# A change to a kernel

A Trainium2 kernel in raw Bass. Each change is traced through the code before it is run; then its result is given, and at the end why.

## The inputs

From the reference program:

~~~python
D_MODEL = 1024
BATCH = 1
SEQ = 1024
DEPTH = 1
HEAD_DIM = 64
N_HEADS = 8
N_KV_HEADS = 2
GQA_GROUP = N_HEADS // N_KV_HEADS
ATTN_WIDTH = N_HEADS * HEAD_DIM
KV_WIDTH = N_KV_HEADS * HEAD_DIM
POOL_WIDTH = D_MODEL // 2
POOL_WINDOWS = (2, 4, 8, 16)
N_POOL_GROUPS = len(POOL_WINDOWS)
POOL_GROUP_DIM = POOL_WIDTH // N_POOL_GROUPS
MAX_POOL_WINDOW = max(POOL_WINDOWS)
IN_WIDTH = ATTN_WIDTH + 2 * KV_WIDTH + POOL_WIDTH
MIX_WIDTH = ATTN_WIDTH + POOL_WIDTH
WINDOW = 128
BLOCK = 128
ROT_DIM = HEAD_DIM // 4
ROPE_THETA = 500000.0
D_FF = 4 * D_MODEL
N_MOD = 6
EPS = 1e-6
MAX_START = 1024
kernel_name = "hybrid_swa_sink_pool_adaln_block"
_drawn_inputs = setup_inputs
def setup_inputs(seed: int = 0) -> dict:
    key = jax.random.key(seed)
    ks = jax.random.split(key, 20)
    f32 = jnp.float32
    nrm = lambda k, shape, s: jax.random.normal(k, shape, f32) * s
    x = nrm(ks[0], (BATCH, SEQ, D_MODEL), 1.0)
    c = nrm(ks[1], (BATCH, D_MODEL), 1.0)
    start = jax.random.randint(ks[2], (BATCH, 1), 0, MAX_START, dtype=jnp.int32)
    positions = (start + jnp.arange(SEQ, dtype=jnp.int32)[None, :]).astype(jnp.int32)
    return {
        "x": x,
        "c": c,
        "positions": positions,
        "w_ada": nrm(ks[3], (DEPTH, D_MODEL, N_MOD * D_MODEL), 0.5 * D_MODEL ** -0.5),
        "b_ada": nrm(ks[4], (DEPTH, N_MOD * D_MODEL), 0.01),
        "norm1_g": 1.0 + nrm(ks[5], (DEPTH, D_MODEL), 0.05),
        "w_in": nrm(ks[6], (DEPTH, D_MODEL, IN_WIDTH), D_MODEL ** -0.5),
        "q_norm_g": 1.0 + nrm(ks[7], (DEPTH, HEAD_DIM), 0.05),
        "k_norm_g": 1.0 + nrm(ks[8], (DEPTH, HEAD_DIM), 0.05),
        "attn_sinks": nrm(ks[9], (DEPTH, N_HEADS), 0.5),
        "pool_w": nrm(ks[10], (DEPTH, N_POOL_GROUPS, POOL_GROUP_DIM, POOL_GROUP_DIM), POOL_GROUP_DIM ** -0.5),
        "pool_scale": 1.0 + nrm(ks[11], (DEPTH, POOL_WIDTH), 0.1),
        "w_o": nrm(ks[12], (DEPTH, MIX_WIDTH, D_MODEL), MIX_WIDTH ** -0.5),
        "norm2_g": 1.0 + nrm(ks[13], (DEPTH, D_MODEL), 0.05),
        "w_mlp_in": nrm(ks[14], (DEPTH, D_MODEL, D_FF), D_MODEL ** -0.5),
        "w_mlp_out": nrm(ks[15], (DEPTH, D_FF, D_MODEL), D_FF ** -0.5),
    }
def setup_inputs(seed=0):
    import zlib
    import numpy as np
    out = dict(_drawn_inputs(seed))
    spreads = {}
    factors = {'b_ada': 3.505,
     'norm1_g': 5.162,
     'q_norm_g': 8.0,
     'k_norm_g': 8.0,
     'attn_sinks': 200.0,
     'pool_scale': 2.726,
     'norm2_g': 7.256}
    for name, (base, spread) in spreads.items():
        noise = np.random.default_rng([zlib.crc32(name.encode()), seed]).standard_normal(out[name].shape)
        drawn = base * np.exp(spread * noise) if base else spread * noise
        out[name] = __import__('jax').numpy.asarray(drawn.astype(out[name].dtype))
    for name, factor in factors.items():
        out[name] = (out[name] * factor).astype(out[name].dtype)
    return out
~~~

## The kernel

This version passes the check below. Parts that the changes do not touch are left out, as marked.

~~~python
from contextlib import ExitStack
import concourse.bass as bass
import numpy as np
from concourse import mybir
P = 128
F32 = mybir.dt.float32
F32R = mybir.dt.float32r
BF16 = mybir.dt.bfloat16
I32 = mybir.dt.int32
ALU = mybir.AluOpType
ACT = mybir.ActivationFunctionType
AX_X = mybir.AxisListType.X
# ... lines 13 to 17 left out
EPS = 1e-6
# ... lines 19 to 21 left out
SH1, SC1, G1, SH2, SC2, G2 = range(6)
# ... lines 23 to 29 left out
    shape = list(a.shape)
    shape[axis] = n
    return a.to_broadcast(shape)
def build(nc, x, c, positions, w_ada, b_ada, norm1_g, w_in, q_norm_g, k_norm_g, attn_sinks,
          pool_w, pool_scale, w_o, norm2_g, w_mlp_in, w_mlp_out, out):
    S, D = x.shape[1], x.shape[2]
# ... lines 36 to 42 left out
    G = NH // NKV
    NP = pool_w.shape[1]
    NT = S // P
    KD = D // P
    NB = FF // FB
    NF = FB // P
# ... lines 49 to 59 left out
    with ExitStack() as ctx:
        def sem(name):
            return ctx.enter_context(nc.semaphore(name))
        def sb(name, shape, dt=F32):
            return ctx.enter_context(nc.sbuf_tensor(name, shape, dt))
        ident = sb("ident", [P, P])
        identr = sb("identr", [P, P], F32R)
        ones = sb("ones", [P, P])
        small = sb("small", [P, 256])
        cols = sb("cols", [P, 72])
        a1, b1, a2, b2 = (small[:, 8 * j:8 * j + 8] for j in range(4))
        silu = small[:, 32:40]
        ctmp = small[:, 40:48]
        ssx = small[:, 48:56]
        rx = small[:, 56:64]
# ... lines 75 to 86 left out
        mhalf = small[:, 164:174]
        slots = sb("slots", [P, NT, D])
        raw = sb("raw", [P, RING, 1024])
        acc = sb("acc", [P, D])
        with ExitStack() as mix_ctx:
            def mb(name, shape, dt=F32):
                return mix_ctx.enter_context(nc.sbuf_tensor(name, shape, dt))
            wih = mb("w_in_hi", [P, KD, IN], F32R)
            wil = mb("w_in_lo", [P, KD, IN], F32R)
            xh = mb("xh", [P, 2, D])
# ... lines 97 to 105 left out
            pTh = mb("pT_hi", [P, 2, G, P], F32R)
            pTl = mb("pT_lo", [P, 2, G, P], F32R)
# ... lines 108 to 117 left out
        with ExitStack() as out_ctx:
            def ob(name, shape, dt=F32):
                return out_ctx.enter_context(nc.sbuf_tensor(name, shape, dt))
            woh = ob("w_o_hi", [P, KD, D], F32R)
            wol = ob("w_o_lo", [P, KD, D], F32R)
            g1b = ob("g1_rows", [P, D])
            mTh = ob("mixT_hi", [P, KD, P], F32R)
            mTl = ob("mixT_lo", [P, KD, P], F32R)
            hx = ob("hx", [P, D])
        with ExitStack() as mlp_ctx:
            def lb(name, shape, dt=F32):
                return mlp_ctx.enter_context(nc.sbuf_tensor(name, shape, dt))
# ... lines 130 to 139 left out
        h2T = sb("h2T", [P, NT, 2, KD, P], F32R)
        junk2 = sb("junk2", [P, D], BF16)
        g2b = sb("g2_rows", [P, D])
        psum = ctx.enter_context(nc.psum_tensor("psum", [P, 8, 512], F32))
        def bank(j):
            return psum[:, j, :]
        def banks(j):
            return psum[:, j:j + 2, :].rearrange("p b n -> p (b n)")
# ... lines 148 to 164 left out
        adaln_jobs = ("sh2", "sc2", "g1", "g2")
# ... lines 166 to 175 left out
        c_in, params_in = sem("c_in"), sem("params_in")
# ... lines 177 to 181 left out
        exp_c = sem("exp_c")
# ... lines 183 to 187 left out
        mask_ready = sem("mask_ready")
        mod_summed = sem("mod_summed")
# ... lines 190 to 195 stand in the diff
        wo_hi, wo_lo_pool, wo_lo_dve = sem("wo_hi"), sem("wo_lo_pool"), sem("wo_lo_dve")
        x_squared, x_root, x_scaled = sem("x_squared"), sem("x_root"), sem("x_scaled")
        x_turned = sem("x_turned")
        h_made, h_hi, h_lo = sem("h_made"), sem("h_hi"), sem("h_lo")
        u_done, u_kept = sem("u_done"), sem("u_kept")
        band_done, pooled_kept, pout_done, pout_kept = sem("band_done"), sem("pooled_kept"), sem("pout_done"), sem("pout_kept")
        q_done, kv_done = sem("q_done"), sem("kv_done")
        q_squared, kv_squared, qk_sums, qk_root = sem("q_squared"), sem("kv_squared"), sem("qk_sums"), sem("qk_root")
        q_normed, k_normed, qk_gained, qk_roped = sem("q_normed"), sem("k_normed"), sem("qk_gained"), sem("qk_roped")
        qk_hi, qk_lo = sem("qk_hi"), sem("qk_lo")
        v_hi, v_lo = sem("v_hi"), sem("v_lo")
        q_turned, k_turned, qT_kept, kT_kept = sem("q_turned"), sem("k_turned"), sem("qT_kept"), sem("kT_kept")
        scored, max_ready, exped, den_ready, normed = (sem("scored"), sem("max_ready"), sem("exped"),
                                                       sem("den_ready"), sem("normed"))
        p_turned, pT_hi, pT_lo, pv_done, attn_kept = (sem("p_turned"), sem("pT_hi_ready"), sem("pT_lo_ready"),
# ... lines 211 to 213 left out
        x2_gated = sem("x2_gated")
        x2_ready, x2_squared, x2_root, x2_scaled = sem("x2_ready"), sem("x2_squared"), sem("x2_root"), sem("x2_scaled")
        x2_turned, h2_made, h2_hi, h2_lo = sem("x2_turned"), sem("h2_made"), sem("h2_hi"), sem("h2_lo")
# ... lines 217 to 223 left out
        class Chain:
            def __init__(self, eng, s, base=0):
                self.eng, self.s, self.n, self.base = eng, s, 0, base
            def step(self, ins):
                ins.then_inc(self.s, 1)
                self.n += 1
            def wait(self):
                self.eng.wait_ge(self.s, self.base + self.n)
        def landed(eng, piece):
            n = place[piece]
            buf, use, _ = buffer_of(n)
            eng.wait_ge(raw_in[buf], 16 * use)
            return piece_at(n)
        def freed(eng, n):
            before = buffer_of(n)[2]
            if before < 0:
# ... lines 240 to 246 stand in the diff
                eng.wait_ge(x2_ready, k + 1)
            elif kind == "wo":
                eng.wait_ge(wo_lo_dve if k % 2 else wo_lo_pool, k // 2 + 1)
# ... lines 250 to 277 left out
        cin = small[:, 192:200]
        acc_sc = q2[:, :, :, :].rearrange("p h a d -> p (h a d)")
# ... lines 280 to 282 left out
        def _(sp):
            def load(n):
                kind, k = stream[n]
# ... lines 286 to 312 left out
            for i in range(NT):
                sp.wait_ge(added, 16 * (NB - 1) + 2 * i + 2)
                sp.dma_start(out_rows[i * P:(i + 1) * P, :], slots[:, i, :]).then_inc(out_done, 16)
            sp.wait_ge(out_done, 16 * NT)
# ... lines 317 to 322 stand in the diff
            act.dma_start(posi[64:72, :], positions[0].rearrange("(j p) -> j p", p=P)).then_inc(params_in, 16)
            act.dma_start(scale_row, pool_scale.to_broadcast([P, PW])).then_inc(params_in, 16)
            act.dma_start(poolw[:, :, :], pool_w[0].rearrange("g c d -> c g d")).then_inc(params_in, 16)
# ... lines 326 to 333 stand in the diff
                    act.wait_ge(x_squared, t)
                nc.scalar.activation(junk, xh[:, t % 2, :], ACT.Square,
                                     accum_out=ssx[:, t:t + 1]).then_inc(x_squared, 1)
            def scale_x(t):
                act.wait_ge(x_root, t + 1)
                nc.scalar.activation(xh[:, t % 2, :], xh[:, t % 2, :], ACT.Copy,
                                     scale=rx[:, t:t + 1]).then_inc(x_scaled, 1)
# ... lines 341 to 368 left out
                                 ACT.Sin).then_inc(trig_ready, 1)
            def hi_pT(i, kv):
# ... lines 371 to 379 stand in the diff
                dst = slots[:, i, :].rearrange("p (m q) -> p m q", q=P)
                for e in range(2):
                    r = slice(64 * e, 64 * e + 64)
                    ins = nc.scalar.copy(dst[r, 2 * kv:2 * kv + 2, :], o[r, :, e, :])
                ins.then_inc(attn_kept, 1)
# ... lines 385 to 400 left out
            def keep_pout(i):
                act.wait_ge(pout_done, i + 1)
                nc.scalar.copy(slots[:, i, D - PW:D], bank(7)).then_inc(pout_kept, 1)
# ... lines 404 to 408 left out
            def hi_wo(k):
                a = landed(act, ("wo", k))
                nc.scalar.copy(woh[:, k, :], a).then_inc(wo_hi, 1)
            for t in range(NT):
# ... lines 413 to 415 left out
                    hi_qk(t - 1)
                act.wait_ge(u_done, t + 1)
# ... lines 418 to 430 stand in the diff
                if t >= 1:
                    act.wait_ge(q_turned, t)
                sq = q2[:, :, :, :].rearrange("p h a d -> p (h a d)")
                nc.scalar.activation(sq[:, 0:AW], bank(6), ACT.Square).then_inc(q_squared, 1)
# ... lines 435 to 437 left out
                nc.scalar.activation(sq[:, AW:AW + KVW], psum[:, 3, 0:KVW], ACT.Square).then_inc(kv_squared, 1)
                if t >= 4:
                    act.wait_ge(pv_done, 2 * (t - 2))
                nc.scalar.copy(vv[:, t % 4, :, 0, :, :],
# ... lines 442 to 457 stand in the diff
                else:
                    act.wait_ge(pout_kept, i + 1)
                if i >= 1:
# ... lines 461 to 472 stand in the diff
                nc.scalar.activation(hx[:, :], slots[:, i, :], ACT.Copy, scale=r2[:, i:i + 1]).then_inc(x2_scaled, 1)
            def hi_h2(i, h):
# ... lines 475 to 514 stand in the diff
                    nc.scalar.copy(w1h[:, 4 * j:4 * j + 4, :], raw[:, j, :].rearrange("p (k n) -> p k n", k=4)).then_inc(w1_hi, 1)
# ... lines 516 to 531 left out
            def relu_slot_free(eng, b, u):
                if isinstance(b, int) and 2 * NF * b + u - 2 < 0:
                    return
                eng.wait_ge(act_sq, 2 * NF * b + u - 1)
# ... lines 536 to 541 stand in the diff
                hi_h2(i - 1, 1)
# ... lines 543 to 549 stand in the diff
            mlp_block(0, False)
# ... lines 551 to 554 left out
        def _(dve):
            own_d = Chain(dve, own["dve"])
# ... lines 557 to 565 left out
            def add_piece(target_acc, piece, k, done):
                a = landed(dve, piece)
                if k == 0:
                    v.tensor_scalar(target_acc, a, silu[:, 0:1], None, ALU.mult).then_inc(done, 1)
                else:
                    v.scalar_tensor_tensor(out=target_acc, in0=a, scalar=silu[:, k:k + 1], in1=target_acc,
                                           op0=ALU.mult, op1=ALU.add).then_inc(done, 1)
            def angles():
# ... lines 574 to 593 left out
                own_d.wait()
                v.tensor_scalar(a1_, a3, -1.0, float(np.pi / 2), ALU.mult, ALU.add).then_inc(angles_ready, 1)
            for n in range(2 * KD):
                if n >= 1:
# ... lines 598 to 605 stand in the diff
                    own_d.step(v.tensor_scalar(nsink, sink, -1.0, None, ALU.mult))
                    v.tensor_tensor(poolw[:, :, :].rearrange("p g d -> p (g d)"),
                                    poolw[:, :, :].rearrange("p g d -> p (g d)"), scale_row, ALU.mult).then_inc(poolw_ready, 1)
                if n == KD + 2:
                    dve.wait_ge(rows_turned, 1)
# ... lines 611 to 625 stand in the diff
            def lo_h(t):
# ... lines 627 to 634 left out
            for k in range(KD):
                a = landed(dve, ("wqkv", k))
# ... lines 637 to 647 stand in the diff
                g = slice(kv * G, kv * G + G)
                own_d.step(v.tensor_reduce(mx[:, g], banks(4).rearrange("p (h n) -> p h n", h=G)[:, :, 0:w], AX_X, ALU.max))
                own_d.wait()
                own_d.step(v.scalar_tensor_tensor(out=negm[:, g], in0=mx[:, g], scalar=-SCALE, in1=nsink[:, g],
# ... lines 652 to 654 left out
            def dens(i, kv):
                g = slice(kv * G, kv * G + G)
                dve.wait_ge(exped, 2 * i + kv + 1)
                own_d.step(v.tensor_tensor(den[:, g], den[:, g], es[:, g], ALU.add))
                own_d.wait()
                if i >= 1:
                    dve.wait_ge(normed, 2 * (i - 1) + kv + 1)
                v.reciprocal(rden[:, g], den[:, g]).then_inc(den_ready, 1)
            def lo_qk(i):
                dve.wait_ge(qk_hi, i + 1)
                v.tensor_tensor(q2[:, :, 1, :].bitcast(F32R), qkn[:, 0:NH, :], q2[:, :, 0, :], ALU.subtract)
                for e in range(NKV):
                    ins = v.tensor_tensor(k2[:, e, 1, :, :].bitcast(F32R), bcast(qkn[:, NH + e, :], 1, 2),
                                          k2[:, e, 0, :, :], ALU.subtract)
                ins.then_inc(qk_lo, 1)
            def keep_kT(i):
# ... lines 671 to 673 left out
                v.tensor_copy(kT[:, :, :, i % 2, :],
                              bank(3).rearrange("p (g a n) -> p g a n", g=NKV, a=2)).then_inc(kT_kept, 1)
            def lo_wo(k):
# ... lines 677 to 685 stand in the diff
                    dens(t - 2, 0)
                    maxes(t - 2, 1)
                if t >= 1:
# ... lines 689 to 703 stand in the diff
                                                     scalar=cols[:, 8 * G1 + k:8 * G1 + k + 1],
                                                     in1=acc[:, k * P:(k + 1) * P], op0=ALU.mult, op1=ALU.add)
                    ins.then_inc(gate_biased, 1)
                if t in (2, 4):
                    dst, m = (b2, SH2) if t == 2 else (a2, SC2)
# ... lines 709 to 721 left out
                v.tensor_reduce(ssq, q2[:, :, :, :].rearrange("p h a d -> p (h a d)")[:, 0:AW + KVW]
                                .rearrange("p (h d) -> p h d", d=HEAD_DIM), AX_X, ALU.add).then_inc(qk_sums, 1)
                if t + 1 < NT:
# ... lines 725 to 730 stand in the diff
                v.tensor_tensor(qkn[:, 0:NH, :], bank(6).rearrange("p (h d) -> p h d", d=HEAD_DIM),
                                bcast(rq[:, 0:NH], 2, HEAD_DIM), ALU.mult).then_inc(q_normed, 1)
                dve.wait_ge(v_hi, t + 1)
                v.tensor_tensor(qkn[:, NH:NHN, :], psum[:, 3, 0:KVW].rearrange("p (h d) -> p h d", d=HEAD_DIM),
                                bcast(rq[:, NH:NHN], 2, HEAD_DIM), ALU.mult).then_inc(k_normed, 1)
                v.tensor_tensor(vv[:, t % 4, :, 1, :, :],
# ... lines 737 to 743 stand in the diff
                                slots[:, i, 512 * h:512 * h + 512].rearrange("p (k n) -> p k n", n=P),
                                mTh[:, 4 * h:4 * h + 4, :].bitcast(F32), ALU.subtract).then_inc(mix_lo, 1)
            def make_h2(i, h):
                dve.wait_ge(x2_turned, 2 * i + h + 1)
                for j in range(4):
                    k = 4 * h + j
                    ins = v.tensor_scalar(hx[:, k * P:(k + 1) * P], bank(3)[:, j * P:(j + 1) * P],
                                          a2[:, k:k + 1], b2[:, k:k + 1], ALU.mult, ALU.add)
# ... lines 752 to 758 stand in the diff
            def add_g2(k):
                if k == 0:
                    dve.wait_ge(mod_turned, 4)
                else:
# ... lines 763 to 802 stand in the diff
                    lo_mix(i + 1, 0)
                make_h2(i - 1, 0)
                if i + 1 < NT:
                    lo_mix(i + 1, 1)
# ... lines 807 to 809 left out
            for k in range(KD):
                dve.wait_ge(job_summed, 32)
                ins = v.scalar_tensor_tensor(out=acc[:, k * P:(k + 1) * P], in0=ident[:, :],
# ... lines 813 to 819 left out
            def mlp_block(b):
                for u in range(2 * NF):
# ... lines 822 to 825 left out
                    cut = slice((u // NF) * 512, (u // NF) * 512 + 512)
# ... lines 827 to 835 left out
        def _(pool):
            own_p = Chain(pool, own["pool"])
# ... lines 838 to 844 left out
            own_p.step(g.tensor_copy(identr[:, :], ident[:, :]))
            def lo_wu(j):
                a = landed(pool, ("wu", j))
# ... lines 848 to 863 stand in the diff
            own_p.step(g.affine_select(out=m[:, 0:P], in_=m[:, 0:P], compare_op=ALU.is_gt, fill=MASKED, base=0,
                                       pattern=[[1, P]], channel_multiplier=-1))
            own_p.step(g.affine_select(out=m[:, P:2 * P], in_=m[:, P:2 * P], compare_op=ALU.is_ge, fill=MASKED, base=0,
# ... lines 867 to 895 left out
            pool.wait_ge(own["pool"], own_p.n)
            g.tensor_copy(small[:, 201:202], small[:, 164:165]).then_inc(consts_made, 1)
            def normalise(i, kv):
                pool.wait_ge(den_ready, 2 * i + kv + 1)
# ... lines 900 to 907 stand in the diff
                                ALU.subtract).then_inc(wo_lo_pool, 1)
# ... lines 909 to 921 stand in the diff
                own_p.wait()
# ... lines 923 to 931 left out
                if t == 0:
                    pool.wait_ge(band_done, 1)
                    for i, w in enumerate(POOL_WINDOWS):
                        own_p.step(g.memset(bandc[:, i, 0:w], 1.0 / w))
                        own_p.wait()
                        band_of(i, bandc[:, i, 0:w], 0)
                        if i + 1 < NP:
# ... lines 939 to 968 stand in the diff
                for j in range(2):
                    pool.wait_ge(w1_hi, 2 * b + j + 1)
                    g.tensor_tensor(w1l[:, 4 * j:4 * j + 4, :], raw[:, j, :].rearrange("p (k n) -> p k n", k=4),
                                    w1h[:, 4 * j:4 * j + 4, :].bitcast(F32), ALU.subtract).then_inc(w1_lo, 1)
            def prepare_w2(b, use):
                for j in range(2):
                    pool.wait_ge(raw_in[2 + j], 16 * use)
                    g.tensor_tensor(raw[:, 2 + j, :], raw[:, 2 + j, :], g2b[:, :], ALU.mult).then_inc(w2_gated, 1)
                for j in range(2):
                    pool.wait_ge(w2_hi, 2 * b + j + 1)
# ... lines 979 to 985 stand in the diff
            with pool.Fori(1, NB - 1) as b:
# ... lines 987 to 990 left out
        def _(pe):
            mm = nc.tensor.matmul
            def tr(o, i, rows_=P):
                return nc.tensor.transpose(o, i, ident[0:rows_, 0:rows_])
            def three(o, wh, wl, ah, al, first, last):
                mm(o, wh, ah, start=first, stop=False)
                mm(o, wh, al, start=False, stop=False)
                return mm(o, wl, ah, start=False, stop=last)
# ... lines 999 to 1008 stand in the diff
                for k in range(KD):
# ... lines 1010 to 1017 left out
            def turn_p(i, kv):
                pe.wait_ge(normed, 2 * i + kv + 1)
                if kv:
                    pe.wait_ge(pT_lo, 2 * i + 1)
                else:
                    pe.wait_ge(exped, 2 * i + 2)
                for blk in range(1 if i == 0 else 2):
                    for h in range(G):
                        ins = tr(psum[:, 4 + blk, h * P:(h + 1) * P], pr[:, kv, h, blk * P:(blk + 1) * P])
                ins.then_inc(p_turned, 1)
# ... lines 1028 to 1058 left out
            def pool_out(i):
                if i == 0:
                    pe.wait_ge(poolw_ready, 1)
                pe.wait_ge(pooled_kept, i + 1)
                for j in range(NP):
                    ins = mm(psum[:, 7, j * P:(j + 1) * P], poolw[:, j, :], pooledT[:, j * P:(j + 1) * P],
                             start=True, stop=True)
                ins.then_inc(pout_done, 1)
# ... lines 1067 to 1092 left out
            turn_x(0)
            pe.wait_ge(params_in, 16 * 9)
# ... lines 1095 to 1104 stand in the diff
                    score(t - 2, 1)
                if t >= 1:
                    pool_out(t - 1)
# ... lines 1108 to 1112 left out
                if t >= 1:
                    pe.wait_ge(q_normed, t)
                project(bank(6), 0, AW, t).then_inc(q_done, 1)
# ... lines 1116 to 1123 stand in the diff
                if t >= 1:
                    pe.wait_ge(kT_kept, t)
                project(psum[:, 3, 0:2 * KVW], AW, QKV, t).then_inc(kv_done, 1)
# ... lines 1127 to 1134 left out
                if t >= 1:
                    pe.wait_ge(qT_kept, t)
                    pe.wait_ge(kT_kept, t)
                    if t == 1:
# ... lines 1139 to 1152 stand in the diff
                    pe.wait_ge(mix_lo, 2 * i + k // 4 + 1)
                for n in range(2):
                    ins = three(bank(pair + n), mTh[:, k, :], mTl[:, k, :], woh[:, k, 512 * n:512 * n + 512],
                                wol[:, k, 512 * n:512 * n + 512], k == 0, k == KD - 1)
                if k % 4 == 3:
                    ins.then_inc(wo_used, 1)
            def project_out_half(i, h):
                for k in range(4 * h, 4 * h + 4):
                    project_out(i, k)
            def turn_x2(i, h):
                if h == 0:
                    pe.wait_ge(x2_scaled, i + 1)
                if i == 0 and h == 0:
                    pe.wait_ge(kT_kept, NT)
                else:
                    pe.wait_ge(h2_made, 2 * i + h)
                for j in range(4):
# ... lines 1170 to 1212 stand in the diff
                turn_x2(i - 1, 0)
                project_out(i, 6)
                project_out(i, 7)
                turn_x2(i - 1, 1)
            def mlp_block(b, first):
                for u in range(2 * NF):
                    f, n = u % NF, u // NF
                    if first:
                        if u == 0:
                            pe.wait_ge(attn_kept, 2 * NT)
                            pe.wait_ge(h2_lo, NT)
                        if u == 1:
# ... lines 1225 to 1231 stand in the diff
                        if u == 3:
                            pe.wait_ge(h2_made, 2 * NT)
# ... lines 1234 to 1243 left out
                for n in range(2 * NT):
                    i, half = n // 2, n % 2
                    cut = slice(512 * half, 512 * half + 512)
# ... lines 1247 to 1266 left out
def kernel(**inputs):
# ... lines 1268 to 1275 left out
    shape = inputs["x"].shape
# ... lines 1277 to 1280 left out
~~~

## The check

Each version is built for the chip and then run in the instruction-level simulator with its race detector on. The run must end, and the outputs must be finite and agree with the reference within bounds. A version can fail by a data race, a semaphore race, a deadlock, NaN or inf, wrong values, a read of memory that it has not written, or a refusal by the build. The simulator fills memory that was never written with NaN and refuses most reads of bytes that still belong to an earlier tile.

## Change 1, to the kernel above

~~~diff
--- before.py
+++ after.py
@@ -190,6 +190,7 @@
         job_summed = sem("job_summed")
         gate_biased = sem("gate_biased")
         mod_turned = sem("mod_turned")
+        sc1_turned = sem("sc1_turned")
         mod_taken = sem("mod_taken")
         wu_hi, wu_lo = sem("wu_hi"), sem("wu_lo")
         wqkv_hi, wqkv_lo = sem("wqkv_hi"), sem("wqkv_lo")
@@ -240,7 +241,7 @@
                 return
             kind, k = stream[before]
             if kind in ("sh1", "sc1"):
-                eng.wait_ge(mod_summed, k + 1 + (KD if kind == "sc1" else 0))
+                eng.wait_ge(mod_summed, k + 1 + (KD if kind == "sc1" else 0) + (kind == "sc1" and k == KD - 1))
             elif kind in adaln_jobs:
                 eng.wait_ge(job_summed, KD * adaln_jobs.index(kind) + k + 1)
             elif kind == "x":
@@ -317,6 +318,8 @@
         @block.scalar
         def _(act):
             own_a = Chain(act, own["act"])
+            act.wait_ge(c_in, 16)
+            nc.scalar.activation(ctmp, cin, ACT.Exp, scale=-1.0).then_inc(exp_c, 1)
             act.dma_start(rows[0:48, :], b_ada[0].rearrange("(j p) -> j p", p=P)).then_inc(params_in, 16)
             act.dma_start(rows[48:56, :], norm1_g[0].rearrange("(j p) -> j p", p=P)).then_inc(params_in, 16)
             act.dma_start(rows[56:64, :], norm2_g[0].rearrange("(j p) -> j p", p=P)).then_inc(params_in, 16)
@@ -326,8 +329,6 @@
             act.dma_start(gqk[:, 0, :], q_norm_g.to_broadcast([P, HEAD_DIM])).then_inc(params_in, 16)
             act.dma_start(gqk[:, 1, :], k_norm_g.to_broadcast([P, HEAD_DIM])).then_inc(params_in, 16)
             act.dma_start(sink, attn_sinks.to_broadcast([P, NH])).then_inc(params_in, 16)
-            act.wait_ge(c_in, 16)
-            nc.scalar.activation(ctmp, cin, ACT.Exp, scale=-1.0).then_inc(exp_c, 1)
             def square_x(t):
                 act.wait_ge(x_in[t % 2], 16 * (t // 2 + 1))
                 if t >= 1:
@@ -371,9 +372,8 @@
                 act.wait_ge(p_turned, 2 * i + kv + 1)
                 if 2 * i + kv >= 1:
                     act.wait_ge(pv_done, 2 * i + kv)
-                nb = 1 if i == 0 else 2
-                nc.scalar.copy(pTh[:, 0:nb, :, :].rearrange("p b h q -> p b (h q)"),
-                               psum[:, 4:4 + nb, :]).then_inc(pT_hi, 1)
+                for blk in range(1 if i == 0 else 2):
+                    nc.scalar.copy(pTh[:, blk, :, :].rearrange("p h q -> p (h q)"), bank(4 + blk)).then_inc(pT_hi, 1)
             def keep_attn(i, kv):
                 act.wait_ge(pv_done, 2 * i + kv + 1)
                 o = bank(0).rearrange("p (m e q) -> p m e q", e=2, q=P)
@@ -418,13 +418,16 @@
                 if t >= 2:
                     act.wait_ge(band_done, t)
                 nc.scalar.copy(usb[:, t % 2, :], bank(0)).then_inc(u_kept, 1)
+                if t + 1 < NT:
+                    if t >= 1:
+                        act.wait_ge(pout_done, t)
+                    square_x(t + 1)
                 if t >= 2:
                     exps(t - 2, 1)
+                if t + 1 < NT:
+                    scale_x(t + 1)
                 if t >= 1:
                     keep_pout(t - 1)
-                if t + 1 < NT:
-                    square_x(t + 1)
-                    scale_x(t + 1)
                 if t >= 1:
                     keep_qT(t - 1)
                 act.wait_ge(q_done, t + 1)
@@ -442,16 +445,19 @@
                                bcast(psum[:, 3, KVW:2 * KVW].rearrange("p (g d) -> p g d", g=NKV), 2, 2)).then_inc(v_hi, 1)
                 if t + 1 < NT:
                     hi_h(t + 1)
+                if t == NT - 1:
+                    hi_wo(0)
                 if t >= 2:
                     keep_attn(t - 2, 0)
                     hi_pT(t - 2, 1)
+                if t == NT - 1:
+                    hi_wo(1)
                 act.wait_ge(band_done, t + 1)
                 act.wait_ge(x_squared, min(t + 2, NT))
                 nc.scalar.copy(pooledT[:, :], bank(7)).then_inc(pooled_kept, 1)
                 if t >= 2:
                     keep_attn(t - 2, 1)
-            for k in range(4):
-                hi_wo(k)
+            hi_wo(2)
             def hi_mix(i, h):
                 if h == 0:
                     act.wait_ge(attn_kept, 2 * i + 2)
@@ -461,12 +467,13 @@
                     act.wait_ge(wo_used, 2 * (i - 1) + h + 1)
                 nc.scalar.copy(mTh[:, 4 * h:4 * h + 4, :],
                                slots[:, i, 512 * h:512 * h + 512].rearrange("p (k n) -> p k n", n=P)).then_inc(mix_hi, 1)
-            def norm_x2(i):
+            def square_x2(i):
                 act.wait_ge(x2_ready, i + 1)
                 if i >= 1:
                     act.wait_ge(x2_squared, i)
                 nc.scalar.activation(junk2[:, :], slots[:, i, :], ACT.Square,
                                      accum_out=ss2[:, i:i + 1]).then_inc(x2_squared, 1)
+            def scale_x2(i):
                 act.wait_ge(x2_root, i + 1)
                 if i >= 1:
                     act.wait_ge(h2_lo, 2 * i)
@@ -475,40 +482,43 @@
                 act.wait_ge(h2_made, 2 * i + h + 1)
                 nc.scalar.copy(h2T[:, i, 0, 4 * h:4 * h + 4, :],
                                hx[:, 512 * h:512 * h + 512].rearrange("p (k n) -> p k n", n=P)).then_inc(h2_hi, 1)
+            hi_mix(0, 0)
+            keep_pout(NT - 1)
             exps(NT - 2, 0)
             hi_qk(NT - 1)
+            hi_wo(3)
+            hi_mix(0, 1)
             exps(NT - 2, 1)
-            keep_pout(NT - 1)
             keep_qT(NT - 1)
             hi_wo(4)
             hi_wo(5)
-            hi_pT(NT - 2, 0)
-            hi_mix(0, 0)
-            hi_mix(0, 1)
             hi_wo(6)
             hi_wo(7)
+            hi_pT(NT - 2, 0)
+            hi_mix(1, 0)
+            hi_mix(1, 1)
             keep_attn(NT - 2, 0)
-            hi_mix(1, 0)
             hi_pT(NT - 2, 1)
+            square_x2(0)
+            scale_x2(0)
+            hi_mix(2, 0)
             keep_attn(NT - 2, 1)
-            hi_mix(1, 1)
             exps(NT - 1, 0)
-            norm_x2(0)
-            hi_mix(2, 0)
+            hi_mix(2, 1)
+            hi_h2(0, 0)
             exps(NT - 1, 1)
-            hi_h2(0, 0)
-            hi_mix(2, 1)
             hi_h2(0, 1)
+            square_x2(1)
+            scale_x2(1)
             hi_pT(NT - 1, 0)
-            norm_x2(1)
             hi_mix(3, 0)
+            hi_mix(3, 1)
             keep_attn(NT - 1, 0)
             hi_h2(1, 0)
             hi_pT(NT - 1, 1)
-            hi_mix(3, 1)
+            square_x2(2)
             hi_h2(1, 1)
-            keep_attn(NT - 1, 1)
-            norm_x2(2)
+            scale_x2(2)
             def hi_w1(b, use):
                 for j in range(2):
                     act.wait_ge(raw_in[j], 16 * use)
@@ -536,6 +546,8 @@
             for i in range(3, NT):
                 if i + 1 < NT:
                     hi_mix(i + 1, 0)
+                if i == 3:
+                    keep_attn(NT - 1, 1)
                 hi_h2(i - 1, 0)
                 if i + 1 < NT:
                     hi_mix(i + 1, 1)
@@ -543,7 +555,8 @@
                 if i == NT - 1:
                     act.wait_ge(wo_used, 2 * NT - 1)
                     hi_w1(0, MLP_USE + 1)
-                norm_x2(i)
+                square_x2(i)
+                scale_x2(i)
             hi_h2(NT - 1, 0)
             hi_h2(NT - 1, 1)
             act.wait_ge(wo_used, 2 * NT)
@@ -598,8 +611,14 @@
                     dve.wait_ge(mod_summed, n)
                 if n < KD:
                     add_piece(acc[:, :], ("sh1", n), n, mod_summed)
+                elif n < 2 * KD - 1:
+                    add_piece(acc_sc, ("sc1", n - KD), n - KD, mod_summed)
                 else:
-                    add_piece(acc_sc, ("sc1", n - KD), n - KD, mod_summed)
+                    a = landed(dve, ("sc1", KD - 1))
+                    for h in range(2):
+                        cut = slice(512 * h, 512 * h + 512)
+                        v.scalar_tensor_tensor(out=acc_sc[:, cut], in0=a[:, cut], scalar=silu[:, KD - 1:KD],
+                                               in1=acc_sc[:, cut], op0=ALU.mult, op1=ALU.add).then_inc(mod_summed, 1)
                 if n == KD:
                     dve.wait_ge(params_in, 16 * 9)
                     v.tensor_copy(rows[64:72, :], posi[64:72, :]).then_inc(posf_ready, 1)
@@ -611,15 +630,23 @@
                     v.tensor_copy(cols[:, :], psum[:, 4, 0:72]).then_inc(cols_ready, 1)
             dve.wait_ge(cols_ready, 1)
             dve.wait_ge(mod_turned, 1)
-            own_d.step(v.tensor_tensor(b1, psum[:, 0, 0:KD], cols[:, 8 * SH1:8 * SH1 + 8], ALU.add))
-            v.tensor_tensor(a1, psum[:, 0, KD:2 * KD], cols[:, 8 * SC1:8 * SC1 + 8], ALU.add).then_inc(mod_taken, 1)
+            v.tensor_tensor(b1, psum[:, 0, 0:KD], cols[:, 8 * SH1:8 * SH1 + 8], ALU.add).then_inc(mod_taken, 1)
             dve.wait_ge(mod_taken, 1)
-            own_d.step(v.scalar_tensor_tensor(out=a1, in0=a1, scalar=1.0, in1=cols[:, 48:56], op0=ALU.add, op1=ALU.mult))
-            own_d.wait()
+            def scale_1(h):
+                c4 = slice(4 * h, 4 * h + 4)
+                dve.wait_ge(sc1_turned, h + 1)
+                own_d.step(v.tensor_tensor(a1[:, c4], psum[:, 1 + h, 0:4],
+                                           cols[:, 8 * SC1 + 4 * h:8 * SC1 + 4 * h + 4], ALU.add))
+                own_d.wait()
+                own_d.step(v.scalar_tensor_tensor(out=a1[:, c4], in0=a1[:, c4], scalar=1.0,
+                                                  in1=cols[:, 48 + 4 * h:52 + 4 * h], op0=ALU.add, op1=ALU.mult))
+                own_d.wait()
             def make_h(t):
                 dve.wait_ge(x_turned, t + 1)
                 for k in range(KD):
-                    ins = v.tensor_scalar(xh[:, t % 2, k * P:(k + 1) * P], banks(1)[:, k * P:(k + 1) * P],
+                    if t == 0 and k % 4 == 0:
+                        scale_1(k // 4)
+                    ins = v.tensor_scalar(xh[:, t % 2, k * P:(k + 1) * P], banks(6 if t == 0 else 1)[:, k * P:(k + 1) * P],
                                           a1[:, k:k + 1], b1[:, k:k + 1], ALU.mult, ALU.add)
                     if k % 4 == 3:
                         ins.then_inc(h_made, 1)
@@ -637,11 +664,12 @@
                 dve.wait_ge(wqkv_hi, k + 1)
                 v.tensor_tensor(wil[:, k, 0:QKV], a[:, 0:QKV], wih[:, k, 0:QKV].bitcast(F32), ALU.subtract).then_inc(wqkv_lo, 1)
             def lo_pT(i, kv):
-                dve.wait_ge(pT_hi, 2 * i + kv + 1)
                 nb = 1 if i == 0 else 2
-                v.tensor_tensor(pTl[:, 0:nb, :, :].rearrange("p b h q -> p b (h q)"), psum[:, 4:4 + nb, :],
-                                pTh[:, 0:nb, :, :].rearrange("p b h q -> p b (h q)").bitcast(F32),
-                                ALU.subtract).then_inc(pT_lo, 1)
+                for blk in range(nb):
+                    dve.wait_ge(pT_hi, kv + 1 if i == 0 else 2 * (2 * i + kv) - 2 + blk + 1)
+                    ins = v.tensor_tensor(pTl[:, blk, :, :].rearrange("p h q -> p (h q)"), bank(4 + blk),
+                                          pTh[:, blk, :, :].rearrange("p h q -> p (h q)").bitcast(F32), ALU.subtract)
+                ins.then_inc(pT_lo, 1)
             def maxes(i, kv):
                 dve.wait_ge(scored, 2 * i + kv + 1)
                 w = P if i == 0 else 2 * P
@@ -677,9 +705,19 @@
                 dve.wait_ge(wo_hi, k + 1)
                 v.tensor_tensor(wol[:, k, :], piece_at(place[("wo", k)]), woh[:, k, :].bitcast(F32),
                                 ALU.subtract).then_inc(wo_lo_dve, 1)
+            def add_job_pieces(pieces):
+                for n in pieces:
+                    if n >= 1:
+                        dve.wait_ge(job_summed, n)
+                    if n in (8, 16):
+                        dve.wait_ge(mod_turned, n // 8 + 1)
+                    add_piece(acc[:, :], (adaln_jobs[n // 8], n % 8), n % 8, job_summed)
+            early_pieces = ([], range(4, 6), [], range(10, 12), range(14, 16), range(18, 20), range(22, 24), [])
+            late_pieces = (range(0, 4), range(6, 8), range(8, 10), range(12, 14), range(16, 18), range(20, 22), [], [])
             for t in range(NT):
                 if t >= 2:
                     maxes(t - 2, 0)
+                add_job_pieces(early_pieces[t])
                 if t >= 1:
                     lo_qk(t - 1)
                 if t >= 2:
@@ -689,15 +727,9 @@
                     keep_kT(t - 1)
                 if t >= 2:
                     dens(t - 2, 1)
-                if t < 6:
-                    for j in range(4):
-                        n = 4 * t + j
-                        if n >= 1:
-                            dve.wait_ge(job_summed, n)
-                        if n in (8, 16):
-                            dve.wait_ge(mod_turned, n // 8 + 1)
-                        add_piece(acc[:, :], (adaln_jobs[n // 8], n % 8), n % 8, job_summed)
-                if t == 5:
+                if t >= 1:
+                    add_job_pieces(late_pieces[t])
+                if t == 6:
                     for k in range(KD):
                         dve.wait_ge(job_summed, 24)
                         ins = v.scalar_tensor_tensor(out=acc[:, k * P:(k + 1) * P], in0=ident[:, :],
@@ -725,6 +757,8 @@
                     lo_h(t + 1)
                 if t >= 2:
                     lo_pT(t - 2, 1)
+                if t == 0:
+                    add_job_pieces(late_pieces[0])
                 dve.wait_ge(qk_root, t + 1)
                 if t >= 1:
                     dve.wait_ge(qk_lo, t)
@@ -737,7 +771,6 @@
                                 bcast(psum[:, 3, KVW:2 * KVW].rearrange("p (g d) -> p g d", g=NKV), 2, 2),
                                 vv[:, t % 4, :, 0, :, :].bitcast(F32), ALU.subtract).then_inc(v_lo, 1)
             lo_wo(1)
-            lo_wo(3)
             def lo_mix(i, h):
                 dve.wait_ge(mix_hi, 2 * i + h + 1)
                 v.tensor_tensor(mTl[:, 4 * h:4 * h + 4, :],
@@ -752,7 +785,7 @@
                 ins.then_inc(h2_made, 1)
             def make_x2(i):
                 dve.wait_ge(wo_used, 2 * i + 2)
-                v.tensor_tensor(slots[:, i, :], banks(6 if i % 2 else 1), g1b[:, :], ALU.mult).then_inc(x2_gated, 1)
+                v.tensor_tensor(slots[:, i, :], banks(1 if i % 2 else 6), g1b[:, :], ALU.mult).then_inc(x2_gated, 1)
                 a = landed(dve, ("x", i))
                 dve.wait_ge(x2_gated, i + 1)
                 v.tensor_tensor(slots[:, i, :], slots[:, i, :], a, ALU.add).then_inc(x2_ready, 1)
@@ -763,40 +796,42 @@
                     dve.wait_ge(job_summed, 24 + k)
                 add_piece(acc[:, :], ("g2", k), k, job_summed)
             maxes(NT - 2, 0)
+            lo_mix(0, 0)
+            dens(NT - 2, 0)
             lo_qk(NT - 1)
-            dens(NT - 2, 0)
             maxes(NT - 2, 1)
+            lo_wo(3)
+            lo_mix(0, 1)
             keep_kT(NT - 1)
             dens(NT - 2, 1)
-            dve.wait_ge(mod_turned, 4)
-            v.tensor_copy(g1b[:, :], banks(6)).then_inc(mod_taken, 1)
-            lo_pT(NT - 2, 0)
-            lo_mix(0, 0)
-            lo_mix(0, 1)
             lo_wo(5)
             lo_wo(7)
+            lo_pT(NT - 2, 0)
+            dve.wait_ge(mod_turned, 4)
+            v.tensor_copy(g1b[:, :], banks(1)).then_inc(mod_taken, 1)
             lo_mix(1, 0)
+            dve.wait_ge(mod_taken, 4)
+            make_x2(0)
+            lo_mix(1, 1)
             lo_pT(NT - 2, 1)
-            lo_mix(1, 1)
-            make_x2(0)
+            add_g2(0)
+            lo_mix(2, 0)
             maxes(NT - 1, 0)
             dens(NT - 1, 0)
-            add_g2(0)
-            lo_mix(2, 0)
+            make_h2(0, 0)
             maxes(NT - 1, 1)
-            make_h2(0, 0)
+            make_h2(0, 1)
+            lo_mix(2, 1)
             dens(NT - 1, 1)
-            lo_mix(2, 1)
             make_x2(1)
-            make_h2(0, 1)
+            add_g2(1)
             lo_pT(NT - 1, 0)
-            add_g2(1)
             lo_mix(3, 0)
             make_h2(1, 0)
+            make_x2(2)
+            make_h2(1, 1)
             lo_pT(NT - 1, 1)
             lo_mix(3, 1)
-            make_x2(2)
-            make_h2(1, 1)
             add_g2(2)
             for i in range(3, NT):
                 if i + 1 < NT:
@@ -848,16 +883,6 @@
                 pool.wait_ge(wu_hi, j + 1)
                 g.tensor_tensor(wil[:, 2 * j:2 * j + 2, QKV:IN], a.rearrange("p (k n) -> p k n", k=2),
                                 wih[:, 2 * j:2 * j + 2, QKV:IN].bitcast(F32), ALU.subtract).then_inc(wu_lo, 1)
-            def root(dst, src, n, done):
-                own_p.step(g.tensor_scalar(dst, src, 1.0 / n, EPS, ALU.mult, ALU.add))
-                own_p.wait()
-                g.tensor_tensor(dst, dst, mhalf[:, 0:dst.shape[1]], ALU.pow).then_inc(done, 1)
-            def root_x(t):
-                pool.wait_ge(x_squared, t + 1)
-                root(rx[:, t:t + 1], ssx[:, t:t + 1], D, x_root)
-            root_x(0)
-            lo_wu(0)
-            lo_wu(1)
             m = qkn[:, :, :].rearrange("p h d -> p (h d)")[:, 0:2 * P]
             own_p.step(g.memset(m, 0.0))
             own_p.wait()
@@ -900,8 +925,16 @@
                 w = P if i == 0 else 2 * P
                 r = slice(kv * G, kv * G + G)
                 g.tensor_tensor(pr[:, kv, :, 0:w], pr[:, kv, :, 0:w], bcast(rden[:, r], 2, w), ALU.mult).then_inc(normed, 1)
-            lo_wu(2)
-            lo_wu(3)
+            def root(dst, src, n, done):
+                own_p.step(g.tensor_scalar(dst, src, 1.0 / n, EPS, ALU.mult, ALU.add))
+                own_p.wait()
+                g.tensor_tensor(dst, dst, mhalf[:, 0:dst.shape[1]], ALU.pow).then_inc(done, 1)
+            def root_x(t):
+                pool.wait_ge(x_squared, t + 1)
+                root(rx[:, t:t + 1], ssx[:, t:t + 1], D, x_root)
+            root_x(0)
+            for j in range(KD // 2):
+                lo_wu(j)
             def lo_wo(k):
                 pool.wait_ge(wo_hi, k + 1)
                 g.tensor_tensor(wol[:, k, :], piece_at(place[("wo", k)]), woh[:, k, :].bitcast(F32),
@@ -909,13 +942,16 @@
             for t in range(NT):
                 if t >= 2:
                     normalise(t - 2, 0)
-                    normalise(t - 2, 1)
                 if t + 1 < NT:
                     root_x(t + 1)
+                if t >= 2:
+                    normalise(t - 2, 1)
                 pool.wait_ge(qk_sums, t + 1)
                 if t >= 1:
                     pool.wait_ge(k_normed, t)
                 root(rq, ssq, HEAD_DIM, qk_root)
+                if t == NT - 1:
+                    lo_wo(0)
                 pool.wait_ge(k_normed, t + 1)
                 own_p.step(g.tensor_tensor(qkn[:, 0:NH, :], qkn[:, 0:NH, :], bcast(gqk[:, 0, :], 1, NH), ALU.mult))
                 own_p.step(g.tensor_tensor(qkn[:, NH:NHN, :], qkn[:, NH:NHN, :], bcast(gqk[:, 1, :], 1, NKV), ALU.mult))
@@ -939,30 +975,31 @@
                             own_p.step(less_token(i, w))
                             own_p.wait()
                     less_token(NP - 1, POOL_WINDOWS[-1]).then_inc(consts_made, 1)
-            lo_wo(0)
             lo_wo(2)
             def root_x2(i):
                 pool.wait_ge(x2_squared, i + 1)
                 root(r2[:, i:i + 1], ss2[:, i:i + 1], D, x2_root)
-            def lo_h2(i):
-                for h in range(2):
-                    pool.wait_ge(h2_hi, 2 * i + h + 1)
-                    g.tensor_tensor(h2T[:, i, 1, 4 * h:4 * h + 4, :],
-                                    hx[:, 512 * h:512 * h + 512].rearrange("p (k n) -> p k n", n=P),
-                                    h2T[:, i, 0, 4 * h:4 * h + 4, :].bitcast(F32), ALU.subtract).then_inc(h2_lo, 1)
+            def lo_h2(i, h):
+                pool.wait_ge(h2_hi, 2 * i + h + 1)
+                g.tensor_tensor(h2T[:, i, 1, 4 * h:4 * h + 4, :],
+                                hx[:, 512 * h:512 * h + 512].rearrange("p (k n) -> p k n", n=P),
+                                h2T[:, i, 0, 4 * h:4 * h + 4, :].bitcast(F32), ALU.subtract).then_inc(h2_lo, 1)
             normalise(NT - 2, 0)
+            lo_wo(4)
             normalise(NT - 2, 1)
-            lo_wo(4)
             lo_wo(6)
+            root_x2(0)
             normalise(NT - 1, 0)
-            root_x2(0)
+            lo_h2(0, 0)
+            lo_h2(0, 1)
             normalise(NT - 1, 1)
-            lo_h2(0)
             root_x2(1)
-            lo_h2(1)
+            lo_h2(1, 0)
             root_x2(2)
+            lo_h2(1, 1)
             for i in range(3, NT):
-                lo_h2(i - 1)
+                lo_h2(i - 1, 0)
+                lo_h2(i - 1, 1)
                 if i + 1 < NT:
                     root_x2(i)
             def lo_w1(b):
@@ -979,7 +1016,8 @@
                     g.tensor_tensor(w2l[:, j, :], raw[:, 2 + j, :], w2h[:, j, :].bitcast(F32), ALU.subtract).then_inc(w2_lo, 1)
             lo_w1(0)
             root_x2(NT - 1)
-            lo_h2(NT - 1)
+            lo_h2(NT - 1, 0)
+            lo_h2(NT - 1, 1)
             pool.wait_ge(mod_taken, 5)
             prepare_w2(0, MLP_USE + 1)
             lo_w1(1)
@@ -999,10 +1037,10 @@
             def turn_x(t):
                 pe.wait_ge(x_scaled, t + 1)
                 for k in range(KD):
-                    ins = tr(banks(1)[:, k * P:(k + 1) * P], xh[:, t % 2, k * P:(k + 1) * P])
+                    ins = tr(banks(6 if t == 0 else 1)[:, k * P:(k + 1) * P], xh[:, t % 2, k * P:(k + 1) * P])
                 ins.then_inc(x_turned, 1)
             def column_sums(o, sums):
-                for k in range(KD):
+                for k in range(o.shape[1]):
                     ins = mm(o[:, k:k + 1], sums[:, k * P:(k + 1) * P], ones[:, 0:1], start=True, stop=True)
                 return ins
             def project(o, a, b, t, u=False):
@@ -1095,10 +1133,10 @@
             pe.wait_ge(posf_ready, 1)
             tr(psum[:, 4, 0:72], rows[0:72, :], 72).then_inc(rows_turned, 1)
             pe.wait_ge(mod_summed, KD)
-            column_sums(psum[:, 0, 0:KD], acc)
-            pe.wait_ge(mod_summed, 2 * KD)
-            column_sums(psum[:, 0, KD:2 * KD], acc_sc).then_inc(mod_turned, 1)
-            pe.wait_ge(mod_taken, 1)
+            column_sums(psum[:, 0, 0:KD], acc).then_inc(mod_turned, 1)
+            for h in range(2):
+                pe.wait_ge(mod_summed, 2 * KD + h)
+                column_sums(psum[:, 1 + h, 0:4], acc_sc[:, 512 * h:512 * h + 512]).then_inc(sc1_turned, 1)
             for t in range(NT):
                 project_u(t)
                 if t >= 2:
@@ -1116,8 +1154,6 @@
                 if t + 1 < NT:
                     if t >= 1:
                         pe.wait_ge(qT_kept, t)
-                    else:
-                        pe.wait_ge(h_made, 2)
                     turn_x(t + 1)
                 if t >= 2:
                     turn_p(t - 2, 0)
@@ -1139,14 +1175,15 @@
                         pe.wait_ge(mask_ready, 2)
                     score(t - 1, 0)
             def project_out(i, k):
-                pair = 6 if i % 2 else 1
+                pair = 1 if i % 2 else 6
                 if k == 0:
                     if i >= 2:
                         pe.wait_ge(x2_gated, i - 1)
                     elif i == 1:
                         pe.wait_ge(mod_taken, 4)
                     else:
-                        pe.wait_ge(qT_kept, NT)
+                        pe.wait_ge(q_normed, NT)
+                        pe.wait_ge(pout_kept, NT)
                 if i == 0:
                     pe.wait_ge(wo_lo_dve if k % 2 else wo_lo_pool, k // 2 + 1)
                 if k % 4 == 0:
@@ -1170,43 +1207,48 @@
                     k = 4 * h + j
                     ins = tr(bank(3)[:, j * P:(j + 1) * P], hx[:, k * P:(k + 1) * P])
                 ins.then_inc(x2_turned, 1)
-            def gate_rows():
+            def gate_rows(pair):
                 for n in range(2):
-                    ins = mm(bank(6 + n), ones[:, :], acc[:, 512 * n:512 * n + 512], start=True, stop=True)
+                    ins = mm(bank(pair + n), ones[:, :], acc[:, 512 * n:512 * n + 512], start=True, stop=True)
                 ins.then_inc(mod_turned, 1)
             def attend_late(i, kv):
                 pe.wait_ge(attn_kept, 2 * i + kv)
                 attend(i, kv)
+            pool_out(NT - 1)
             score(NT - 2, 1)
-            pool_out(NT - 1)
             turn_qk(NT - 1)
-            pe.wait_ge(q_normed, NT)
-            pe.wait_ge(pout_kept, NT)
+            project_out_half(0, 0)
+            turn_p(NT - 2, 0)
+            pe.wait_ge(qT_kept, NT)
             pe.wait_ge(gate_biased, 1)
-            gate_rows()
-            turn_p(NT - 2, 0)
-            project_out_half(0, 0)
+            gate_rows(1)
+            project_out_half(0, 1)
             attend_late(NT - 2, 0)
             turn_p(NT - 2, 1)
-            project_out_half(0, 1)
+            project_out_half(1, 0)
             attend_late(NT - 2, 1)
-            pe.wait_ge(qT_kept, NT)
             pe.wait_ge(kT_kept, NT)
             score(NT - 1, 0)
-            project_out_half(1, 0)
+            project_out_half(1, 1)
             turn_x2(0, 0)
             score(NT - 1, 1)
-            project_out_half(1, 1)
             turn_x2(0, 1)
+            project_out_half(2, 0)
             turn_p(NT - 1, 0)
-            project_out_half(2, 0)
+            project_out_half(2, 1)
+            turn_x2(1, 0)
             attend_late(NT - 1, 0)
-            turn_x2(1, 0)
             turn_p(NT - 1, 1)
-            project_out_half(2, 1)
             turn_x2(1, 1)
+            project_out_half(3, 0)
             attend_late(NT - 1, 1)
-            for i in range(3, NT):
+            project_out(3, 4)
+            project_out(3, 5)
+            turn_x2(2, 0)
+            project_out(3, 6)
+            project_out(3, 7)
+            turn_x2(2, 1)
+            for i in range(4, NT):
                 project_out_half(i, 0)
                 project_out(i, 4)
                 project_out(i, 5)
@@ -1225,7 +1267,7 @@
                             turn_x2(NT - 1, 0)
                             pe.wait_ge(x2_gated, NT)
                             pe.wait_ge(gate_biased, 2)
-                            gate_rows()
+                            gate_rows(6)
                             turn_x2(NT - 1, 1)
                         if u == NF:
                             pe.wait_ge(h2_lo, 2 * NT)
~~~

### Trace

1. Hunks in diff order.
 - New semaphore `sc1_turned`. `freed` asks 17 of `mod_summed` for the last `sc1` piece.
 - Act: the Exp into `ctmp` moves ahead of nine DMAs.
 - `hi_pT` is split per block, so `pT_hi` counts per block.
 - Act loop: `square_x` and `scale_x` move, with a new `pout_done` wait. `hi_wo(0)` and `hi_wo(1)` enter trip 7.
 - `norm_x2` splits in two, and the Act tail is reordered.
 - DVE: the last `sc1` piece is halved; `b1` alone comes from bank 0; `scale_1` reads banks 1 and 2; `make_h(0)` reads banks 6 and 7.
 - DVE: `lo_pT` runs per block, job pieces are rescheduled, `make_x2` swaps banks, and the tail is reordered.
 - Pool: `root_x(0)` and `lo_wu` move later, `lo_h2` runs per half, and the tail is reordered.
 - PE: `turn_x(0)` goes to banks 6/7, column sums are split, two waits go, and `project_out`, `gate_rows` and the tail change.

2. `mod_summed`. Trip n=15 waits for 15, then two disjoint halves raise it to 16 and 17. PE waits `2 * KD + h`, which is 16 then 17, and `freed` gives 7+1+8+1 = 17. `column_sums` now runs `o.shape[1]` columns: 8 for bank 0, 4 for each `sc1` half, and 512 columns of `acc_sc` are four blocks of 128. The counts match.

3. Does dropping `pe.wait_ge(mod_taken, 1)` let `project_u(0)` overwrite bank 0? DVE itself waits `mod_taken` 1 before `make_h`, and the projection multiplies h operands that follow `make_h(0)`. The read of bank 0 is therefore finished first. `scale_1` reads banks 1 and 2 with `own_d.wait()` after each step, before the matching `h_made`. `turn_x(1)`, which writes banks 1 and 2, follows projections over all eight k on PE, so the removed `h_made` wait is carried by those operands. `project(bank(6), ...)` likewise follows the reads of banks 6/7. While DVE reads bank 1, PE may fill bank 2; the Trainium skill's PSUM page makes a collision a matter of bank and quadrant, so these do not meet.

4. `pT_hi`. Row 0 gives one increment per kv: 1, 2. For i=1, kv=0 the formula gives 3 then 4; i=1, kv=1 gives 5 and 6; i=7, kv=1 gives 29 and 30. The increments total 2+7*4 = 30. The body of `attend` is left out; the printed `pT_lo` increment follows both blocks.

5. `junk` seems to share `pooledT`, from the `x_squared` wait before the pooled copy. At t=1 `square_x(2)` now waits `pout_done` 1, replacing the cover of `keep_pout(0)`. Can that stall? PE reaches `pool_out(t-1)` after `score(t-2, 1)`, which needs only earlier Act work. Pool's `root_x(t+1)` follows `normalise(t-2, 0)`, fed by DVE `dens(t-2, 0)`, itself ahead of `maxes(t-2, 1)`. Act's `exps(t-2, 1)` then `scale_x` drain without a cycle.

6. Early `hi_wo(0)`: `woh` reuses the `w_in` bytes. `w_in_hi` and `w_in_lo` take 8*1280*4 = 40960 bytes each, 81920 together. The out tensors are 32768+32768+4096*4 = 81920. At trip 7 the write follows the V copy out of the kv projection, the last projection on PE; matmuls complete in program order per the Trainium skill's TensorE page. Old weights are done. Pool's `lo_wo(0)` waits `wo_hi` 1, and Act needs nothing later from Pool before it.

7. Job pieces. They run 0-3 at t=0, 4-7 at 1, 8-9 at 2, 10-13 at 3, 14-17 at 4, 18-21 at 5, 22-23 at 6: all 24 in order. Piece 8 waits `mod_turned` 2 and piece 16 waits 3. PE's sums sit in left-out lines; DVE takes them at t=2 and t=4, and pieces 14 and 15 come early in trip 4. The gate bias moves to t=6 with `job_summed` 24, after piece 23.

8. Tail, first part. Act `hi_mix(0, 0)`, `keep_pout(7)`, `exps(6, 0)`; DVE `maxes(6, 0)`, `lo_mix(0, 0)`, `dens(6, 0)`; PE `pool_out(7)`, `score(6, 1)`, `turn_qk(7)`. `project_out(0, 0)` writes 6/7 after `q_normed` 8 and `pout_kept` 8, the last readers. `project_out_half(0, 0)` needs `wo_lo_dve` 2 from `lo_wo(3)`, fed by `hi_wo(3)` after `hi_qk(7)`; Pool passes `lo_wo(2)` on `wo_hi` 3. `gate_rows(1)` waits `qT_kept` 8 for banks 1/2. DVE copies them and raises `mod_taken` to 4, which `project_out(1, 0)` awaits. No cycle shows.

9. Tail, middle. `make_x2(0)` needs `wo_used` 2, given by PE before `attend_late(6, 0)`. `hi_mix(2, 1)` needs `wo_used` 4 from half (1,1), which needs `mix_lo` 4, already issued before `lo_pT(6, 1)`. `scale_x2(1)` needs `x2_root` 2 and `h2_lo` 2; Pool passes `lo_h2(0, 1)` on `hi_h2(0, 1)` and `normalise(7, 1)` on `dens(7, 1)`. `lo_h2(1, 1)` waits `h2_hi` 4, which Act raises before `scale_x2(2)`. `hi_mix(4, 0)` needs `wo_used` 7, raised before `attend_late(7, 1)`, so the moved `keep_attn(7, 1)` comes in time.

10. Bank swap at the end: row 7 now uses banks 1/2. MLP u=0 runs before the `x2_gated` wait; its `attn_kept` wait fits bank 0, though the bank line is left out. From u=1 on, `x2_gated` NT has been awaited. `gate_rows(6)` overwrites row 6's banks, gated earlier.

11. Pool's `root_x(0)` now follows the constants. Would those constants wait on PE work behind `turn_x(0)`? Printed lines wait only on Pool's own counter; the rest are left out. `mhalf` is written no later than before relative to its use. The Exp's `c_in` is not raised by any of Act's nine DMAs, so moving it first blocks nothing seen.

12. Nothing found fails. The riskiest new access is the early write of `woh` over `w_in`, closed by the kv projection that the V copy follows. The remaining doubt lies in left-out waits of `attend` and the Pool constants. The forecast is a pass.

Verdict before the run: it passes the check (chance of passing: 80 in 100).

### Result

The version passed the check.

## Why change 1 passed

A near version deadlocked:

~~~text
DeadlockException: Deadlock detected!
simulate(): machine quiescent with 44 timeline(s) still parked — deadlock:
  core 0 I-1315: parked on SemWait { wait: SyncWait { sync_type: semaphore, id: 171, ant_name: Some("scored"), wait_mode: sem_ge_imm, wait_value: Some(3), wait_reg: None }, receive_overhead_ns: 7 }
  core 0 I-134: parked on SemWait { wait: SyncWait { sync_type: semaphore, id: 128, ant_name: Some("job_summed"), wait_mode: sem_ge_imm, wait_value: Some(11), wait_reg: None }, receive_overhead_ns: 0 }
[cut]
~~~

From that version to this one:

~~~diff
--- before.py
+++ after.py
@@ -631,5 +631,6 @@
             dve.wait_ge(cols_ready, 1)
             dve.wait_ge(mod_turned, 1)
-            own_d.step(v.tensor_tensor(b1, psum[:, 0, 0:KD], cols[:, 8 * SH1:8 * SH1 + 8], ALU.add))
+            v.tensor_tensor(b1, psum[:, 0, 0:KD], cols[:, 8 * SH1:8 * SH1 + 8], ALU.add).then_inc(mod_taken, 1)
+            dve.wait_ge(mod_taken, 1)
             def scale_1(h):
                 c4 = slice(4 * h, 4 * h + 4)
~~~

The easiest place to break was the count of `mod_taken`. Change 1 splits the old first step: only `b1` is now taken from bank 0 there, and `a1` is formed later in `scale_1` from banks 1 and 2. The old increment sat on the `a1` add, which the change removes. The new line keeps one increment: `v.tensor_tensor(b1, psum[:, 0, 0:KD], ...).then_inc(mod_taken, 1)`, followed by `dve.wait_ge(mod_taken, 1)`.

Later waits are absolute: `pe.wait_ge(mod_taken, 4)` before row 1, `dve.wait_ge(mod_taken, 4)` before `make_x2(0)`, `pool.wait_ge(mod_taken, 5)`. With one increment lost, every later value is one short. That rule comes from the code.

The near version lacked the increment and this wait, and it deadlocked. Its `scored` wait for 3 fits `maxes(1, 0)` in DVE trip 3 (2*1+0+1). Its `job_summed` wait for 11 fits the buffer of `sc2` piece 2 (8*1+2+1), which DVE sums only after those maxes. So PE never finished `score(1, 0)`, the end of its trip 2. Likely PE was held earlier by a `mod_taken` wait in a left-out line; the printed part of the message does not name it.

The new wait also shows that `b1` is ready for `make_h` in this version, as do the `own_d.wait()` calls in `scale_1`.

The trace in hindsight. The forecast was right. Step 3 named the wait beside the increment that decides, "DVE itself waits `mod_taken` 1 before `make_h`", but used it for the bank 0 overwrite. Step 8 took `mod_taken` at 4 without adding up the increments: 1 at `b1` and 1 at `g1b` are printed, and the two between them are in left-out lines, likely at t=2 and t=4. So the main risk was only partly closed. Steps 4, 7, 10 and 11 also leaned on left-out lines (`attend`, the job sums, the MLP bank, the Pool constants). The passing run settles those doubts for the simulator; the chip is not run.

To carry over. When a change removes or splits the instruction that carries a semaphore increment, recount every later absolute wait on that semaphore, on all engines, and see that the replacement keeps the total or that the waits are changed to match the new count.
